# A change to a kernel

A Trainium2 kernel in Tile. Each change is traced through the code before it is run; then its result is given, and at the end why.

## The inputs

From the reference program:

~~~python
D_MODEL = 1024
BATCH = 1
SEQ = 512
DEPTH = 1
ATTN_HEADS = 8
ATTN_KV_HEADS = 2
ATTN_GROUP = ATTN_HEADS // ATTN_KV_HEADS
ATTN_HEAD_DIM = 64
ATTN_WIDTH = ATTN_HEADS * ATTN_HEAD_DIM
KV_WIDTH = ATTN_KV_HEADS * ATTN_HEAD_DIM
WINDOW = 128
ATTN_BLOCK = 128
HGRN_HEADS = 4
HGRN_DK = 128
HGRN_DV = 128
HGRN_WIDTH = HGRN_HEADS * HGRN_DK
HGRN_V_WIDTH = HGRN_HEADS * HGRN_DV
HGRN_CHUNK = 32
N_BRANCHES = 2
IN_WIDTH = ATTN_WIDTH + 2 * KV_WIDTH + 2 * HGRN_WIDTH + 2 * HGRN_V_WIDTH + N_BRANCHES * D_MODEL
PEER_HEADS = 8
PEER_N_KEYS = 128
PEER_N_EXPERTS = PEER_N_KEYS * PEER_N_KEYS
PEER_KEY_DIM = 128
PEER_TOPK = 16
PEER_TOKEN_BLOCK = 128
EPS = 1e-6
MASK_VALUE = -1e30
NSA_HEADS = 8
NSA_KV_GROUPS = 2
NSA_HPG = NSA_HEADS // NSA_KV_GROUPS
NSA_HEAD_DIM = 64
NSA_WIDTH = NSA_HEADS * NSA_HEAD_DIM
NSA_KV_WIDTH = NSA_KV_GROUPS * NSA_HEAD_DIM
CMP_BLOCK = 32
CMP_STRIDE = 16
CMP_HIDDEN = 128
SLC_BLOCK = 64
SLC_TOPK = 16
WINDOW_2 = 512
N_BRANCH = 3
MLA_HEADS = 8
def setup_inputs(seed=0):
    out = dict(first_inputs(seed))
    for name, value in second_inputs(seed + 1).items():
        if name != "x":
            out[name + "_2"] = value
    return out
def setup_inputs(seed=0):
    import zlib
    import numpy as np
    out = dict(_drawn_inputs(seed))
    spreads = {}
    factors = {'hgrn_lb_logits': 4.482,
     'hgrn_norm_g': 3.29,
     'norm_final_g': 2.875,
     'ada_b_2': 8.0,
     'norm_g_2': 8.0,
     'cmp_pos_2': 8.0,
     'cmp_k_w1_2': 6.258,
     'cmp_k_w2_2': 5.691,
     'q_norm_g_2': 8.0,
     'w_q_up_2': 2.933,
     'kv_norm_g_2': 8.0,
     'final_norm_g_2': 2.843}
    for name, (base, spread) in spreads.items():
        noise = np.random.default_rng([zlib.crc32(name.encode()), seed]).standard_normal(out[name].shape)
        drawn = base * np.exp(spread * noise) if base else spread * noise
        out[name] = __import__('jax').numpy.asarray(drawn.astype(out[name].dtype))
    for name, factor in factors.items():
        out[name] = (out[name] * factor).astype(out[name].dtype)
    return out
~~~

## The kernel

This version passes the check below. Parts that the changes do not touch are left out, as marked.

~~~python
import itertools
import math
from contextlib import ExitStack
import numpy as np
import concourse.bass as bass
import concourse.tile as tile
from concourse import mybir
from concourse._compat import with_exitstack
F32 = mybir.dt.float32
F32R = mybir.dt.float32r
BF = mybir.dt.bfloat16
I32 = mybir.dt.int32
# ... lines 13 to 17 left out
S = 512
D = 1024
NT = S // 128
# ... lines 21 to 25 left out
class Base:
# ... lines 27 to 31 left out
        self.flip, self.slot, self.slots = 0, -1, []
    def loads(self, ctx, bufs):
        self.wp = ctx.enter_context(self.tc.tile_pool(name="wp", bufs=bufs, reuse_waits="tile"))
    def splits(self, ctx, bufs, side=None):
# ... lines 36 to 49 left out
    def split(self, hi, lo, src, engine=None):
        self.nc.scalar.activation(hi, src, AF.Copy)
        (engine or self.nc.vector).tensor_tensor(lo, src, hi.bitcast(F32), op=OP.subtract)
# ... lines 53 to 55 left out
        raw = self.wp.tile([128, 1024], F32, name="raw")
        self.nc.sync.dma_start(raw[:, :n], src)
        return raw
    def parts(self, raw, n=1024, engine=None):
        self.slot = (self.slot + 1) % len(self.slots)
# ... lines 61 to 63 left out
        self.split(hi[:, :n], lo[:, :n], raw[:, :n], engine)
# ... lines 65 to 82 left out
    def proj_f(self, w, h, nk=KT, off=0, n=S):
# ... lines 84 to 154 left out
def block1(K):
    nc, tc, A = K.nc, K.tc, K.A
    x_v = A["x"].rearrange("(t p) d -> p t d", p=128)
    with ExitStack() as bctx:
        K.psum(bctx, mm=2, sc=2, tp=2, o=2)
        xt = K.xp.tile([128, NT, D], F32, name="x1")
        h = [K.hp.tile([128, KT, S], F32R, name="hT_hi"), K.hp.tile([128, KT, S], F32R, name="hT_lo")]
        W = A["w_in"]
        first = []
        ga = bctx.enter_context(tc.tile_pool(name="ga", bufs=1)).tile([128, KT, S], F32, name="ga")
        with tc.manual_schedule(), tc.tile_pool(name="nrm", bufs=1, reuse_waits="tile") as T0:
# ... lines 166 to 202 left out
            for tt in range(NT + 2):
# ... lines 204 to 212 left out
                if tt in (3, 4):
                    first.append(K.parts(raw.pop(0), engine=nc.gpsimd))
        P = bctx.enter_context(tc.tile_pool(name="b1", bufs=1))
        sinks = P.tile([128, 8], F32, name="sinks")
        nc.sync.dma_start(sinks, bcast(A["attn_sinks"]))
        gh_col = P.tile([128, 1], F32, name="gh_col")
        nc.sync.dma_start(gh_col, A["hgrn_norm_g"])
        lbl = P.tile([128, 2, 4], F32, name="lbl")
        csil = P.tile([128, D], F32, name="csil")
        nc.sync.dma_start(lbl, A["hgrn_lb_logits"])
        lm = P.tile([128, 4], F32, name="lm")
        le = P.tile([128, 2, 4], F32, name="le")
        lb = P.tile([128, 4], F32, name="lb")
        omlb = P.tile([128, 4], F32, name="omlb")
# ... lines 227 to 238 left out
        def to_tok(pool, dst, p):
            f = pool.tile([128, S], F32, name="ttk", bufs=1)
# ... lines 241 to 246 left out
        vh = P.tile([128, HG_H, NT, 128], F32, name="vh")
        qh = P.tile([128, HG_H, S], F32, name="qh")
        kh = P.tile([128, HG_H, S], F32, name="kh")
        hgs = P.tile([128, HG_H, S], F32, name="hgs")
        def fill_hgrn():
# ... lines 252 to 256 left out
            for hh in range(HG_H):
                to_tok(P, vh[:, hh], col_f())
                yield
            for hh in range(HG_H):
                K.copy(hgs[:, hh], col_f())
                yield
        actx = ExitStack()
        Q = actx.enter_context(tc.tile_pool(name="attn", bufs=1, reuse_waits="tile"))
        qT = Q.tile([128, 4, S], F32, name="qT")
        kT = Q.tile([128, S], F32, name="kT")
        av = Q.tile([128, NT, 128], F32, name="av")
        K.copy(kT, col_f())
        to_tok(P, av, col_f())
        for j in range(4):
            K.copy(qT[:, j], col_f())
        ya = [P.tile([128, 4, S], F32R, name="y_hi"), P.tile([128, 4, S], F32R, name="y_lo")]
        negm = P.tile([128, NT, 8], F32, name="negm")
        sums = P.tile([128, NT, 8], F32, name="sums")
        yo = Q.tile([128, NT, 512], F32, name="yo")
        class Pair:
            def __init__(self, tt, j, o):
                self.tt, self.j, self.o = tt, j, o
                self.k0 = max(tt - 1, 0)
                self.n = (tt + 1 - self.k0) * 128
                self.heads = [(i, j + 4 * i, slice(i * 64, (i + 1) * 64)) for i in range(2)]
            def scores(self):
                tt, n = self.tt, self.n
                sc = [K.bank("sc")[:, :n] for _ in range(2)]
                for i, hh, ps_ in self.heads:
                    nc.tensor.matmul(sc[i], qT[ps_, self.j, tt * 128:(tt + 1) * 128],
                                     kT[ps_, self.k0 * 128:(tt + 1) * 128], start=True, stop=False)
                for i, hh, ps_ in self.heads:
                    nc.tensor.matmul(sc[i], K.identb, abias[:, hh, 256 - n:], start=False, stop=True)
                m = Q.tile([128, 2], F32, name="sm_m", bufs=3)
                for i, hh, ps_ in self.heads:
                    nc.vector.tensor_reduce(m[:, i:i + 1], sc[i], axis=AX.X, op=OP.max)
                    nc.vector.tensor_scalar(m[:, i:i + 1], m[:, i:i + 1], 0.125, sinks[:, hh:hh + 1], op0=OP.mult, op1=OP.max)
                    nc.vector.tensor_scalar(negm[:, tt, hh:hh + 1], m[:, i:i + 1], -1.0, None, op0=OP.mult)
                self.p = [Q.tile([128, 256], F32, name="sm_p", bufs=2) for _ in range(2)]
                for i, hh, ps_ in self.heads:
                    nc.scalar.activation(self.p[i][:, :n], sc[i], AF.Exp, bias=negm[:, tt, hh:hh + 1], scale=0.125,
                                         accum_out=sums[:, tt, hh:hh + 1])
            def turn(self):
                self.pt = []
                for p in self.p:
                    tp = K.bank("tp")
                    for c in range(0, self.n, 128):
                        nc.tensor.transpose(tp[:, c:c + 128], p[:, c:c + 128], K.ident)
                    self.pt.append(Q.tile([128, 256], F32, name="sm_pt", bufs=4))
                    K.copy(self.pt[-1][:, :self.n], tp[:, :self.n])
            def values(self):
                for i, hh, ps_ in self.heads:
                    for c in range(self.n // 128):
                        nc.tensor.matmul(self.o[:, (2 * self.j + i) * 64:(2 * self.j + i + 1) * 64],
                                         self.pt[i][:, c * 128:(c + 1) * 128], av[:, self.k0 + c, ps_],
                                         start=c == 0, stop=(c + 1) * 128 == self.n)
                if self.j == 3:
                    finish(self.tt, self.o)
        def finish(tt, o):
            es = Q.tile([128, 8], F32, name="es", bufs=2)
            nc.vector.tensor_tensor(es, negm[:, tt], sinks, op=OP.add)
            nc.scalar.activation(es, es, AF.Exp)
            nc.vector.tensor_tensor(es, es, sums[:, tt], op=OP.add)
            nc.vector.reciprocal(es, es)
            nc.vector.tensor_tensor(yo[:, tt].rearrange("p (j g d) -> p g j d", g=2, d=64),
                                    o.rearrange("p (j g d) -> p g j d", g=2, d=64),
                                    es.rearrange("p (g j) -> p g j", g=2)[:, :, :, None].to_broadcast([128, 2, 4, 64]),
                                    op=OP.mult)
        def attention():
            last = None
            for tt in range(NT):
                o = K.bank("o")
                for j in range(4):
                    u = Pair(tt, j, o)
                    u.scores()
                    yield 2.0
                    u.turn()
                    if last:
                        last.values()
                    last = u
            last.values()
            for j in range(4):
                p = K.bank("tp")
                for tt in range(NT):
                    nc.tensor.transpose(p[:, tt * 128:(tt + 1) * 128], yo[:, tt, j * 128:(j + 1) * 128], K.ident)
                K.split(ya[0][:, j], ya[1][:, j], p)
        fill = fill_hgrn()
        with tc.manual_schedule(engines={nc.tensor.engine}):
            weave(attention(), fill, 2.0)
            for _ in fill:
                pass
        actx.close()
        gh = K.xp.tile([128, KT, S], F32, name="gh", tag="x1")
        WP = A["w_proj"]
        def fill_gates():
            ada = modulation(K, P, csil)
            for c in range(KT):
                K.copy(ga[:, c], col_f())
                yield
                next(ada)
            nc.scalar.activation(ga, ga, AF.Sigmoid)
            for c2 in range(4):
                w = K.granule(WP[c2])
                for cc in range(2):
                    c = c2 * 2 + cc
                    p = K.proj_f(w, ya, 4, cc * 512)
                    nc.vector.tensor_tensor(ga[:, c], ga[:, c], p, op=OP.mult)
                yield
                next(ada)
            for c in range(KT):
                K.copy(gh[:, c], col_f())
                yield
                next(ada)
            for _ in ada:
                pass
        hctx = ExitStack()
        T = hctx.enter_context(tc.tile_pool(name="hgrn", bufs=1, reuse_waits="tile"))
        NC = S // CH
        cmask = T.tile([128, 128], I32, name="bmask")
        nc.vector.memset(cmask, 0)
        for j in range(4):
            js = slice(j * CH, (j + 1) * CH)
            nc.vector.tensor_scalar(cmask[js, js], K.jp[js, js], 0.0, None, op0=OP.is_ge)
        scm = T.tile([128, NC, CH], F32, name="scm")
        nc.vector.memset(scm, 1.0)
        nc.vector.memset(scm[:, :, 0:1], 0.0)
        at = T.tile([128, NT, 128], F32, name="at")
        nc.vector.memset(at, 0.0)
        lf = T.tile([128, HG_H, S], F32, name="lf")
        nc.scalar.activation(lf, qh, AF.Sigmoid)
        nc.vector.tensor_tensor(qh, qh, lf, op=OP.mult)
        nc.scalar.activation(lf, hgs, AF.Sigmoid)
        nc.vector.tensor_tensor(hgs, hgs, lf, op=OP.mult)
        nc.scalar.activation(lf, kh, AF.Sigmoid)
        for hh in range(HG_H):
            nc.vector.tensor_scalar(lf[:, hh], lf[:, hh], omlb[:, hh:hh + 1], lb[:, hh:hh + 1],
                                    op0=OP.mult, op1=OP.add)
            nc.vector.tensor_scalar(kh[:, hh], lf[:, hh], -1.0, 1.0, op0=OP.mult, op1=OP.add)
        nc.scalar.activation(lf, lf, AF.Ln)
        def hgrn(yh):
            for hh in range(HG_H):
                b = T.tile([128, S], F32, name="b")
                nc.vector.tensor_tensor_scan(b, scm.rearrange("p a b -> p (a b)"), lf[:, hh], 0.0,
                                             op0=OP.mult, op1=OP.add)
                b3 = b.rearrange("p (c t) -> p c t", t=CH)
                blast = b3[:, :, CH - 1:CH]
                e = T.tile([128, S], F32, name="e", bufs=2)
                qd = T.tile([128, S], F32, name="qd")
                nc.scalar.activation(e, b, AF.Exp)
                nc.vector.tensor_tensor(qd, qh[:, hh], e, op=OP.mult)
                e = T.tile([128, S], F32, name="e", bufs=2)
                ki = T.tile([128, S], F32, name="ki")
                nc.scalar.activation(e, b, AF.Exp, scale=-1.0)
                nc.vector.tensor_tensor(ki, kh[:, hh], e, op=OP.mult)
                dec = T.tile([128, NC], F32, name="dec")
                nc.scalar.activation(dec, blast.rearrange("p c t -> p (c t)"), AF.Exp)
                e = T.tile([128, S], F32, name="e", bufs=2)
                nc.vector.tensor_tensor(e.rearrange("p (c t) -> p c t", t=CH), blast.to_broadcast([128, NC, CH]),
                                        b3, op=OP.subtract)
                nc.scalar.activation(e, e, AF.Exp)
                ke = T.tile([128, S], F32, name="ke")
                nc.vector.tensor_tensor(ke, kh[:, hh], e, op=OP.mult)
                yield 1.0
                p = K.bank("sc")
                for tt in range(NT):
                    ts = slice(tt * 128, (tt + 1) * 128)
                    nc.tensor.matmul(p[:, ts], ki[:, ts], qd[:, ts], start=True, stop=True)
                nc.vector.copy_predicated(at, cmask[:, None, :].to_broadcast([128, NT, 128]),
                                          p.rearrange("p (a b) -> p a b", b=128))
                p = K.bank("tp")
                for tt in range(NT):
                    ts = slice(tt * 128, (tt + 1) * 128)
                    nc.tensor.transpose(p[:, ts], ke[:, ts], K.ident)
                keT = T.tile([128, NT, 128], F32, name="keT")
                K.copy(keT.rearrange("p a b -> p (a b)"), p)
                yield 1.0
                st = T.tile([128, NC, 128], F32, name="st")
                nc.gpsimd.memset(st[:, 0], 0.0)
                ds = [K.bank("sc" if j < 2 else "tp") for j in range(4)]
                for c in range(NC - 1):
                    tt, j = divmod(c, 4)
                    js = slice(j * CH, (j + 1) * CH)
                    nc.tensor.matmul(ds[j][:, tt * 128:(tt + 1) * 128], keT[js, tt], vh[js, hh, tt], start=True, stop=True)
                for tt in range(NT):
                    for j in range(4):
                        c, cs = tt * 4 + j, slice(tt * 128, (tt + 1) * 128)
                        if c == 0:
                            nc.vector.tensor_copy(st[:, 1], ds[j][:, cs])
                        elif c + 1 < NC:
                            nc.vector.scalar_tensor_tensor(st[:, c + 1], st[:, c], dec[:, c:c + 1], ds[j][:, cs],
                                                           op0=OP.mult, op1=OP.add)
                yield 1.0
                o = K.bank("o")
                for tt in range(NT):
                    nc.tensor.matmul(o[:, tt * 128:(tt + 1) * 128], at[:, tt], vh[:, hh, tt], start=tt == 0, stop=False)
                for c in range(NC):
                    tt, j = divmod(c, 4)
                    nc.tensor.matmul(o[j * 32:(j + 1) * 32, tt * 128:(tt + 1) * 128], qd[:, c * CH:(c + 1) * CH], st[:, c],
                                     start=False, stop=c >= NC - 4, tile_position=(0, j * 32))
                o3 = o.rearrange("p (t v) -> p t v", v=128)
                sq = T.tile([128, NT, 128], F32, name="sq", tag="e", bufs=2)
                nc.scalar.activation(sq.rearrange("p a b -> p (a b)"), o, AF.Square)
                hss = T.tile([128, NT], F32, name="hss")
                nc.vector.tensor_reduce(hss, sq, axis=AX.X, op=OP.add)
                hr = T.tile([128, NT], F32, name="hr")
                K.rsqrt_mean(hr, hss, 128)
                y = T.tile([128, NT, 128], F32, name="y", tag="ki")
                nc.vector.tensor_tensor(y, o3, hr[:, :, None].to_broadcast([128, NT, 128]), op=OP.mult)
                yield 1.0
                p = K.bank("tp")
                for tt in range(NT):
                    nc.tensor.transpose(p[:, tt * 128:(tt + 1) * 128], y[:, tt], K.ident)
                f = T.tile([128, S], F32, name="yf", tag="e", bufs=2)
# ... lines 470 to 478 stand in the diff
        nc.scalar.activation(gh, gh, AF.Sigmoid)
        mh = [K.hp.tile([128, KT, S], F32R, name="hT_hi"), K.hp.tile([128, KT, S], F32R, name="hT_lo")]
        for c2 in range(4):
            w = K.granule(WP[4 + c2])
            for cc in range(2):
                c = c2 * 2 + cc
                p = K.proj_f(w, yh, 4, cc * 512)
                nc.vector.tensor_tensor(gh[:, c], gh[:, c], p, op=OP.mult)
                nc.gpsimd.tensor_tensor(gh[:, c], gh[:, c], ga[:, c], op=OP.add)
                K.split(mh[0][:, c], mh[1][:, c], gh[:, c])
        w_out = [K.granule(A["w_out"][g]) for g in range(2)]
        hctx.close()
    return mh, w_out
PH, PK, TOPK = 8, 128, 16
LENS = [TOPK // (i + 1) for i in range(TOPK)]
OFFS = [sum(LENS[:i]) for i in range(TOPK)]
NCAND = sum(LENS)
ND = 3
NDT = ND * 128
AHEAD = 42
USTEP = (1, 3, 5)
OHL = 2
FS = 4
FC = 26
FU = 40
PER_B, PER_C = (1.0, 1.5)
TAIL = 14
RATE = 2.7
GB = 4
UF, VF = 2, 2
OT = 8
GT = 32
GA = 4
SCRATCH = {"modrows": (3, D), "gates": (NDT // (GT), 128, PK, GT), "x1_spill": (S, D)}
def top16(K, pool, work, n, tag):
    nc = K.nc
    rest = [pool.tile([128, n], F32, name="rest_" + tag, bufs=len(work)) for _ in work]
    for vals, idx, src in work:
        nc.vector.max(out=vals[:, 0:8], in_=src)
    for (vals, idx, src), r in zip(work, rest):
        nc.vector.match_replace(out=r, in_to_replace=vals[:, 0:8], in_values=src, imm_value=-3.0e38)
    for vals, idx, src in work:
        nc.vector.max_index(out=idx[:, 0:8], in_max=vals[:, 0:8], in_values=src)
    for (vals, idx, src), r in zip(work, rest):
        nc.vector.max(out=vals[:, 8:16], in_=r)
    for (vals, idx, src), r in zip(work, rest):
        nc.vector.max_index(out=idx[:, 8:16], in_max=vals[:, 8:16], in_values=r)
def peer(K, mh, w_out):
    with ExitStack() as ctx:
        ctx.enter_context(K.tc.manual_schedule())
        return peer_body(K, mh, w_out, ctx)
def peer_body(K, mh, w_out, ctx):
    nc, tc, A = K.nc, K.tc, K.A
    K.psum(ctx, mm=4, tp=2, o=2)
    P = ctx.enter_context(tc.tile_pool(name="peer", bufs=1))
    idx0 = P.tile([128, PH * TOPK], I32, name="idx0")
    gate0 = P.tile([128, PH * TOPK], F32, name="gate0")
    act0 = P.tile([128, PH * TOPK], F32, name="act0")
    w0 = P.tile([128, PH * TOPK], F32, name="w0")
    sctx = ctx.enter_context(ExitStack())
    h0 = P.tile([128, D], F32, name="h0")
    x1d = A["x1_spill"].rearrange("(t p) d -> p t d", p=128)
    uctx = ctx.enter_context(ExitStack())
    U = uctx.enter_context(tc.tile_pool(name="usplit", bufs=2, reuse_waits="tile", side="right"))
    acts, up = {}, {}
    act0_ = P.tile([128, NDT], F32, name="act_0")
    def u_stream():
        raw, ws = {}, {}
        def fetch(a):
            if a < PK:
                raw[a] = K.fetch(A["peer_uT"][a])
        def split(a):
            if a >= PK or a in ws:
                return
            engine = nc.gpsimd if a < FC else None
            if a < FS:
                ws[a] = [U.tile([128, 1024], F32R, name="u" + n) for n in ("hi", "lo")]
                K.split(*ws[a], raw.pop(a), engine)
            else:
                ws[a] = K.parts(raw.pop(a), engine=engine)
# ... lines 559 to 587 left out
        K.slot = 1
# ... lines 589 to 639 left out
    with tc.tile_pool(name="route", bufs=1, reuse_waits="tile") as R:
# ... lines 641 to 650 left out
        If = R.tile([128, 2, PH, TOPK + 1], F32, name="If")
        nc.gpsimd.memset(If, 0.0)
        V = R.tile([128, NT, 2, PH, TOPK], F32, name="V")
        I = R.tile([128, NT, 2, PH, TOPK], U32, name="I")
# ... lines 655 to 661 left out
        for c in range(NQ + 2):
# ... lines 663 to 671 left out
            if c < NQ:
                qs[c] = RA.tile([128, S], F32, name="q", bufs=2)
# ... lines 674 to 683 left out
        slots = sctx.enter_context(tc.tile_pool(name="slots", bufs=1, reuse_waits="tile", side="right"))
# ... lines 685 to 712 left out
            at = RB.tile(kh, BF, name="at")
# ... lines 714 to 804 left out
        st = None
# ... lines 806 to 826 left out
    with tc.tile_pool(name="gbuild", bufs=1, reuse_waits="tile") as G:
# ... lines 828 to 868 left out
    def first_tile():
# ... lines 870 to 876 left out
        h2.extend([K.hp.tile([128, KT, S], F32R, name="hT_hi"), K.hp.tile([128, KT, S], F32R, name="hT_lo")])
        yield
        junk = E.tile([128, D], BF, name="junk", bufs=1)
        yield from norms_2(K, x[0], rows, E.tile([128, D], F32, name="gath", bufs=GB), junk, h2, 0, "o")
# ... lines 881 to 886 left out
    vraw, vw, wp = {}, {}, {}
# ... lines 888 to 1042 left out
def block2(K, x, h, wq, out):
    nc, tc, A = K.nc, K.tc, K.A
    with ExitStack() as ctx:
        K.psum(ctx, mm=2, sc=2, tp=2, o=2)
        P = ctx.enter_context(tc.tile_pool(name="b2", bufs=1, reuse_waits="tile"))
        gates = P.tile([128, NT, 24], F32, name="gates")
        has = P.tile([128, 1], F32, name="has")
        cm = P.tile([128, NT, NCMP], BF, name="cm")
        ci = P.tile([128, NCMP], F32, name="ci")
# ... lines 1052 to 1055 left out
        oN = P.tile([128, NT, 512], F32, name="oN")
        qn = P.tile([128, 4, S], F32, name="qn")
        kn = P.tile([128, 2, S], F32, name="kn")
        vn = P.tile([128, NT, 256], F32, name="vn")
        kcF = P.tile([128, 32], F32, name="kcF")
        vc = P.tile([128, 128], F32, name="vc")
# ... lines 1062 to 1069 left out
        with ExitStack() as c1:
            K.splits(c1, 6, "right")
            with tc.tile_pool(name="b2p", bufs=1, reuse_waits="tile", side="right") as T:
# ... lines 1073 to 1112 left out
        T = actx.enter_context(tc.tile_pool(name="att2", bufs=1, reuse_waits="tile"))
# ... lines 1114 to 1277 left out
            mt = late["T"].tile([128, 4, 128], F32, name="mt", bufs=2)
# ... lines 1279 to 1289 left out
        def latents(T, tmp):
# ... lines 1291 to 1297 left out
            lat = late["lat"] = [T.tile([128, 3, S], F32R, name="lat_hi"), T.tile([128, 3, S], F32R, name="lat_lo")]
            p = yield from proj_steps(next(ws), 56)
            g = tmp.tile([128, S], F32, name="sq", bufs=4)
# ... lines 1301 to 1303 left out
            for k in range(3):
# ... lines 1305 to 1320 left out
                sqs.append(tmp.tile([128, S], F32, name="sq", bufs=4))
# ... lines 1322 to 1336 left out
        def blocks():
            with tc.tile_pool(name="cmp", bufs=1, reuse_waits="tile", side="right") as T:
# ... lines 1339 to 1443 left out
            junk = late["T"].tile([128, D], BF, name="sqj")
# ... lines 1445 to 1464 left out
                    t = late["T"].tile([128, 512], F32, name="mt", bufs=2)
# ... lines 1466 to 1490 left out
        def fill():
            with ExitStack() as r:
                R = r.enter_context(tc.tile_pool(name="mla", bufs=1, reuse_waits="tile", side="right"))
                with tc.tile_pool(name="sqs", bufs=1, reuse_waits="tile", side="right") as tmp:
# ... lines 1495 to 1497 left out
                late["heads"] = [M.tile([96, MLA_H, S], F32, name=n) for n in ("kF", "qF")]
                late["heads"].append(M.tile([128, NT, 512], F32, name="vm"))
                late["z"] = [M.tile([128, 4, S], F32, name="z0")]
                yield from gates_z(late["z"][0], 0)
                yield from heads(R)
            late["T"] = Z = ctx.enter_context(tc.tile_pool(name="b2z", bufs=1, reuse_waits="tile", side="right"))
            late["z"].append(Z.tile([128, 4, S], F32, name="z1"))
# ... lines 1505 to 1509 left out
            late["m"] = [K.hp.tile([128, KT, S], F32R, name="hT_hi"), K.hp.tile([128, KT, S], F32R, name="hT_lo")]
# ... lines 1511 to 1604 left out
def kernel(**inputs):
# ... lines 1606 to 1612 left out
    out = nc.dram_tensor("out_0_dram", (S, D), F32, kind="ExternalOutput").ap()
# ... lines 1614 to 1618 left out
    return r.results[0]["out_0_dram"].reshape(1, S, D)
~~~

## The check

Each version is built for the chip and then run in the instruction-level simulator with its race detector on. The run must end, and the outputs must be finite and agree with the reference within bounds. A version can fail by a data race, a semaphore race, a deadlock, NaN or inf, wrong values, a read of memory that it has not written, or a refusal by the build. The simulator fills memory that was never written with NaN and refuses most reads of bytes that still belong to an earlier tile. Tile gives a tile its slot at its first write; tiles of one tag take their slots in the order in which the code first writes them, while other ready work may be reordered; a deadlock over slots is found when the kernel is built. The race detector takes semaphore waits and drains, with what follows from them, as order. Queue order serves between TensorE's matmuls and transposes, except in the row-tile case below; on another engine it does not order a compute instruction's write after an earlier compute instruction's read, whatever the distance. It also counts as data races, when nothing orders them, two engines on one PSUM bank and 32-partition quadrant, reads included; two matmuls from different row tiles of one tiling mode into one bank and quadrant; and two Pool instructions in which different Q7 cores both read or both write the same 16 partitions, the cores being counted from each operand's start partition. A wait on an engine's compute instruction covers its earlier compute instructions. Most reads of SBUF or PSUM bytes last written under another tensor's name are refused, padding included.

## Change 1, to the kernel above

~~~diff
--- before.py
+++ after.py
@@ -470,9 +470,9 @@
                 nc.vector.scalar_tensor_tensor(f, p, gh_col, hgs[:, hh], op0=OP.mult, op1=OP.mult)
                 K.split(yh[0][:, hh], yh[1][:, hh], f)
                 yield 1.0
-        yh = [T.tile([128, 4, S], F32R, name="yh_hi"), P.tile([128, 4, S], F32R, name="yh_lo", tag="y_lo")]
+        yh = [T.tile([128, 4, S], F32R, name="yh_hi"), T.tile([128, 4, S], F32R, name="yh_lo")]
         fill = fill_gates()
-        if True:
+        with tc.manual_schedule(engines={nc.tensor.engine}):
             weave(hgrn(yh), fill, 1.0)
             for _ in fill:
                 pass
~~~

### Trace

1. Hunk line one: `yh[1]` moves from pool `P` (b1) under tag `y_lo`, the slot of `ya[1]`, to a new tag `yh_lo` in `T` (hgrn, bufs=1), shape [128, 4, 512] F32R. Hunk line two: `if True:` becomes `with tc.manual_schedule(engines={nc.tensor.engine})` around the weave of `hgrn(yh)` with `fill_gates()` and the fill remainder. No PSUM tag, index or shape changes.

2. Bytes of `yh_lo`: 4*512*4 = 8192 per partition. `P` does not shrink, because `ya[1]` still owns `y_lo`. So the hgrn pool grows by 8 KiB. Its printed tags: bmask 0.5, scm 2, at 2, lf 8, b 2, e 2*2, qd 2, ki 2 (y shares), ke 2, keT 2, st 16*128*4 = 8, yh_hi 8, small ones under 0.25; about 42.5 KiB, becoming 50.5.

3. Does that fit? Printed neighbours: x1/gh 16, hT_hi and hT_lo 32, ga 16, and `P` with vh, qh, kh, hgs 32, y_hi and y_lo 16, csil 4, ttk 2, small ones. That is about 118.5, so about 169 KiB with the hgrn pool. The Trainium skill's SBUF page gives about 208 KiB usable. The weight pool count, the split slots, the constants and the tiles of `modulation` are left out, so the total cannot be formed. About 39 KiB remain for them; this stays open as a risk.

4. Who writes `yh_lo` before it is read? `K.split(yh[0][:, hh], yh[1][:, hh], f)` runs for hh = 0, 1, 2, 3 and covers 4*512 columns. The reader is `K.proj_f(w, yh, 4, cc * 512)` after the weave. `hctx.close()` follows those reads, so the pool lives long enough. The split's subtract is a VectorE write of SBUF under the same F32R type as before; legal.

5. Does manual TensorE order create a slot cycle? Under the old tag, the first `yh_lo` write waits for the last `ya` read in `K.proj_f(w, ya, 4, cc * 512)`. Fill yields eight times over `ga` copies before the four WP granules, while head 0 ends after five hgrn steps. The split would hold `f` in one `e` slot and head 1's split its `f` in the other, stall the `e` tiles of head 2 and then its `ki`/`qd` matmuls, which could stand in front of the last `ya` projections. With `yh_lo` in its own slot that edge is gone: its first write waits for no projection.

6. PSUM slots, head 0: `sc` is taken for the scores and freed by `copy_predicated`; `tp` is taken for the ke transposes and freed by the copy to `keT`. Then `ds` takes two `sc` and two `tp`, all of them. Their reads, c = 0 into `st[:, 1]` up to c = 14 into `st[:, 15]`, stand before `yield 1.0`. Thus no hgrn bank needs a read that stands after a fill step. `o` is read by Square and by the `y` multiply, both before the next yield. The last `tp` is read into `f` before its yield. Head 1, a middle trip, repeats this with everything released earlier in code order; head 3 likewise.

7. Fill steps: each `col_f()` is copied or multiplied before its yield, so `mm` is not held on any printed line. Whatever `modulation` takes lies in left-out lines; its yields could hold a bank or slot, and that is not guessed at.

8. SBUF tags in code order: `e` bufs=2, three exp uses, then `sq` and `yf`. Each is consumed by the multiply, reduce or split that precedes the next reuse but one. `ki` is read by the score matmuls before `y` takes the tag. `qd` and `st` are last read by the `o` matmuls, before head 1 writes them. All needed TensorE reads precede in TensorE order, so fixing that order closes no loop.

9. Could fixed order expose a conflict between row tiles? `keT[js, tt]` gives row tile j, and each j has its own `ds[j]` bank. The column-tiled `o` matmuls take disjoint partitions `j * 32`. In `o`, only tt == 0 has start=True; code order keeps it first, so the PSUM page's bank-wide bit clear happens before any accumulation there. Manual scheduling constrains order only; the dependency waits are still Tile's.

10. After the weave, `mh` takes hT_hi and hT_lo once the `h` reads of all `col_f()` have finished; the remainder loop `for _ in fill` puts them first in code order. Unchanged.

11. Weighing: no printed line yields a cycle, race or wrong value. The riskiest new access is the write of `yh_lo`, closed by its own `T` slot and the reads ahead of `hctx.close()`. What remains is the 8 KiB of space, which would be a build refusal, and after it a cycle through `modulation`. The forecast is a pass.

Verdict before the run: it passes the check (chance of passing: 80 in 100).

### Result

The version passed the check. It also gave the right result on a Trainium2 chip.

## Why change 1 passed

A near version deadlocked:

~~~text
DeadlockException: Deadlock detected!
Tile st_2284 (needed by I-2285, InstMemset from kernel.py::434) is waiting for a slot of tag 'st' (without tag= or offset=, a tile's tag is its name) of pool 'hgrn' (bufs=1); all of that tag's slots are held by st_1987.
Tile raw_1952 (needed by I-1953, InstDMACopy from kernel.py::57) is waiting for a slot of tag 'raw' (without tag= or offset=, a tile's tag is its name) of pool 'wp' (bufs=4); all of that tag's slots are held by raw_1852, raw_1855, raw_1904, raw_1907.
Tile yh_lo_1591 (needed by I-1851, InstTensorTensor from kernel.py::52) is waiting for a slot of tag 'y_lo' of pool 'b1' (bufs=1); all of that tag's slots are held by y_lo_476.
[cut]
~~~

From that version to this one:

~~~diff
--- before.py
+++ after.py
@@ -342,5 +342,5 @@
                 K.split(ya[0][:, j], ya[1][:, j], p)
         fill = fill_hgrn()
-        with tc.manual_schedule():
+        with tc.manual_schedule(engines={nc.tensor.engine}):
             weave(attention(), fill, 2.0)
             for _ in fill:
@@ -471,7 +471,7 @@
                 K.split(yh[0][:, hh], yh[1][:, hh], f)
                 yield 1.0
-        yh = [T.tile([128, 4, S], F32R, name="yh_hi"), P.tile([128, 4, S], F32R, name="yh_lo", tag="y_lo")]
+        yh = [T.tile([128, 4, S], F32R, name="yh_hi"), T.tile([128, 4, S], F32R, name="yh_lo")]
         fill = fill_gates()
-        with tc.manual_schedule():
+        with tc.manual_schedule(engines={nc.tensor.engine}):
             weave(hgrn(yh), fill, 1.0)
             for _ in fill:
~~~

Rule, from the message: a tile's first write waits until a slot of its tag is released. In the near version `yh[1]` came from `P` with `tag="y_lo"` (bufs=1). I-1851, the subtract in `K.split(yh[0][:, hh], yh[1][:, hh], f)`, waited for y_lo_476, which is `ya[1]`. Its last readers are the `K.proj_f(w, ya, 4, cc * 512)` matmuls in `fill_gates`, after eight yielding `ga` steps. Head 0 reaches its split before its fifth yield, so in code order the write stands ahead of those reads.

Under `tc.manual_schedule()` the other engines were held to code order too. Likely the evacuations and weight splits that the fill needs stood behind that subtract. The four held raw tiles, raw_1852 onward, are numbered after I-1851, and the st_2284 wait fits the same stall.

Here `T.tile([128, 4, S], F32R, name="yh_lo")` has its own slot, so the write waits for no projection. TensorE order remains fixed, but within a head every bank and shared slot is read before its next use needs it. Several things changed together: the slot of `yh_lo`, and the scope of both `tc.manual_schedule` calls. The own slot removes the named wait; whether freeing the other engines alone would have sufficed is not run.

The trace in hindsight. The forecast was right. Step 5 decided it: it found that the old `y_lo` sharing made the head 0 split wait for the `ya` projections, and that the new slot removes that edge. The near version's message names that wait. Steps 6 and 8 rightly closed the PSUM and `e`/`ki` slots. Steps 3 and 7 left the unseen pools and `modulation` open; the pass settles that the 8 KiB fits and that no slot cycle runs through `modulation`. Step 10 rests on the left-out `col_f`.

To carry over. When scheduling is pinned to code order over two woven streams, check each tag shared between them: if the new tile's first write stands in code before the old tile's last read, look for a queue that blocks that read behind the write.
